# A change to a kernel

A Trainium2 kernel in raw Bass. Each change is traced through the code before it is run; then its result is given, and at the end why.

## The inputs

From the reference program:

~~~python
D_MODEL = 1024
BATCH = 1
SEQ = 512
DEPTH = 1
CHUNK = 64
Q_BLOCK = 128
HEAD_DIM = 64
H_DIFF = 4
H_FOX = 6
H_CHUNK = 6
N_PREV_CHUNKS = 8
REL_CLIP = 128
D_FF = 2816
CONV_WIDTH = 3
PLE_DIM = 256
EPS = 1e-6
NEG_INF = -1e30
W_DIFF = H_DIFF * HEAD_DIM
W_FOX = H_FOX * HEAD_DIM
W_CHUNK = H_CHUNK * HEAD_DIM
MIX_WIDTH = W_DIFF + W_FOX + W_CHUNK
IN_SIZES = (W_DIFF,) * 5 + (W_FOX,) * 3 + (H_FOX,) + (W_CHUNK,) * 3
IN_COLS = sum(IN_SIZES)
IN_SPLITS = tuple(int(c) for c in np.cumsum(IN_SIZES)[:-1])
ALIBI_SLOPES = tuple(2.0 ** (-8.0 * (h + 1) / H_DIFF) for h in range(H_DIFF))
SSD_EXPAND = 2
D_SSD = SSD_EXPAND * D_MODEL
SSD_HEADDIM = 64
SSD_HEADS = D_SSD // SSD_HEADDIM
SSD_GROUPS = 8
SSD_STATE = 128
SSD_CONV = 4
SSD_CHUNK = 128
D_XBC = D_SSD + 2 * SSD_GROUPS * SSD_STATE
POOL_WINDOWS = (2, 4, 8, 16)
POOL_GROUPS = len(POOL_WINDOWS)
D_POOL = D_MODEL
POOL_GDIM = D_POOL // POOL_GROUPS
N_BRANCHES = 2
N_EXPERTS = 64
TOP_K = 8
N_EXPERT_GROUPS = 8
def setup_inputs(seed=0):
    out = dict(first_inputs(seed))
    for name, value in second_inputs(seed + 1).items():
        if name != "x":
            out[name + "_2"] = value
    return out
def setup_inputs(seed=0):
    import zlib
    import numpy as np
    out = dict(_drawn_inputs(seed))
    spreads = {}
    factors = {'rel_bias': 3.892,
     'ln_ple': 3.96,
     'norm_mix_g_2': 6.093,
     'conv_b_2': 48.312,
     'D_skip_2': 64.0,
     'ssd_norm_g_2': 51.416,
     'pool_scale_2': 20.559,
     'final_norm_g_2': 7.783,
     'conv_b': 3.03,
     'norm_ffn_g_2': 8.0,
     'router_bias_2': 8.0}
    for name, (base, spread) in spreads.items():
        noise = np.random.default_rng([zlib.crc32(name.encode()), seed]).standard_normal(out[name].shape)
        drawn = base * np.exp(spread * noise) if base else spread * noise
        out[name] = __import__('jax').numpy.asarray(drawn.astype(out[name].dtype))
    for name, factor in factors.items():
        out[name] = (out[name] * factor).astype(out[name].dtype)
    return out
~~~

## The kernel

This version passes the check below. Parts that the changes do not touch are left out, as marked.

~~~python
import math
from contextlib import ExitStack
import concourse.bass as bass
from concourse import mybir
P = 128
T = 512
D = 1024
KD = D // P
TT = T // P
HD = 64
N_DIFF, N_FOX, N_CHUNK = 4, 6, 6
HEADS = N_DIFF + N_FOX + N_CHUNK
FF = 2816
FT = FF // P
# ... lines 15 to 19 left out
SH = 32
HPG = SH // SG
E = 64
EG = 8
# ... lines 24 to 43 left out
    return found, at
COLS, N_COLS = places(COLUMN_SIZES)
SHAPES, N_SHAPES = places(SHAPE_SIZES)
# ... lines 47 to 53 stand in the diff
MAX_BLOCKS = MAX_HALVES // 2
PAD_ROW = T
Y_ROWS = T + P
def two_blocks(nc, A, out_T, u_rows, y_rows):
# ... lines 58 to 63 left out
    with ctx:
# ... lines 65 to 67 left out
        def S(name):
            if name not in sems:
                sems[name] = ctx.enter_context(nc.semaphore(name))
            return sems[name]
# ... lines 72 to 84 left out
        arena_at = nc.sbuf_base
        arena = sb("arena", [P, RING + ARENA])
        banks = [ctx.enter_context(nc.psum_tensor(f"bank{i}", [P, 512], f32)) for i in range(8)]
        NORM = 7
        def lay(first, **shapes):
            made = {}
            for name, shape in shapes.items():
                n = 1
                for s in shape:
                    n *= s
                assert first + n <= RING + ARENA, (name, first + n - RING - ARENA)
                v = arena[:, first:first + n]
                if len(shape) == 2:
                    v = v.rearrange("p (a b) -> p a b", b=shape[1])
                if len(shape) == 3:
                    v = v.rearrange("p (a b c) -> p a b c", b=shape[1], c=shape[2])
                made[name] = v
                first += n
            made["end"] = first
            return made
        def col(name, i=0, n=1):
            return cols[:, COLS[name][0] + i:COLS[name][0] + i + n]
        def const(name):
            a, n = SHAPES[name]
            return shp[:, a:a + n]
        ident, ones, tri = const("ident"), const("ones"), const("tri")
# ... lines 111 to 118 left out
        EXP_A = small[0:SH, 188:189]
        NORM_INV = RECIP
        SQ_SUM = inv[:, 0, :]
# ... lines 122 to 132 stand in the diff
        def pt_slot(u):
            return sq[:, u % 8, :] if u % 8 < 4 else att["pt2"][:, u % 8 - 4, :]
        ffn = lay(RING, hid=(FT, T), cv=(6, T), sg=(2, T), ada=(2, T))
        split_at = arena_at + 4 * ffn["end"]
# ... lines 137 to 145 stand in the diff
        w_low = rounded("w_low", [P, NSLOT, PANEL], arena_at)
        w_low_flat = rounded("w_low_flat", [P, NSLOT * PANEL], arena_at)
        in2_high = rounded("in2_high", [P, 2, PANEL // 2], arena_at + 4 * 2 * PANEL)
        hid_low = rounded("hid_low", [P, FT, T], arena_at + 4 * RING)
# ... lines 150 to 164 left out
        late = lay(dtk["end"], gs=(16, T), tmp=(2, T), y_sq=(4, T))
        Y_SQ, Y_INV = late["y_sq"], sq[:, 2:4, :]
        late["end"] = dtk["end"] + 18 * T
        in2_x = [rounded(f"in2_x{k}", [P, T], at) for k, at in enumerate(
# ... lines 169 to 175 stand in the diff
        yn_high = [rounded("yn_high0", [P, 2, T], arena_at + 4 * (dtk["end"] + 16 * T)), rounded("yn_high1", [P, KD, T], hn_at)]
        br_high = rounded("br_high", [P, 4, D], arena_at + 4 * 2 * PANEL)
        pooled_low = rounded("pooled_low", [P, KD, T], arena_at + 4 * (RING + 16 * T))
        pooled_high = [rounded("pooled_high0", [P, 4, T], sq_at), rounded("pooled_high1", [P, 2, T], inv_at),
# ... lines 180 to 193 left out
        moe.update(lay(moe["end"], ssg=(2, FE), sup=(2, FE), shid=(2, FE), shT=(2, 2 * P), sc=(TT, E), ch=(TT, E), mk=(TT, E),
                       left=(TT, E), sel=(TT, E), start=(TT, E), best=(TT, E), gone=(TT, 4, EG), nb=(E,), bend=(E,),
# ... lines 196 to 206 left out
        PLAN_COLS, _ = places([(name, 1) for name in ("lane", "pos", "free", "pairs", "minus", "half", "back", "expert", "last",
# ... lines 208 to 210 left out
        def pcol(name):
            at, width = PLAN_COLS[name]
# ... lines 213 to 234 left out
        N_QK = 20
        PRODUCTS, _ = places([("z", N_QK + 3 * TT + 1), ("wo", KD), ("up", 2 * FT), ("down", 12), ("ple", 2 * KD),
                              ("x", 9), ("pool", KD), ("ssd", 6 * SG), ("gates", 16), ("ssd_out", 15 + KD),
                              ("pool_out", KD), ("wo2", KD), ("router", 1)])
        PRODUCTS = {name: first for name, (first, _) in PRODUCTS.items()}
        ACT_MADE = {name: n + 1 for n, name in enumerate(("lam_exp", "fg_ln", "c_act", "expA", "dt_ln", "dtp_done",
# ... lines 241 to 243 left out
        PREPARED = {"halved": 0, "lam_dot": 1, "subln": 3, "neg_lam": 4, "tables": 5}
        PANELS = []
        SLOT_OF, BEFORE, latest = [], [], [-1] * NSLOT
# ... lines 247 to 253 left out
        def add_panel(copies, semaphore, value, chosen=None, after=None):
            i = len(PANELS)
            s = latest.index(min(latest)) if chosen is None else chosen
            SLOT_OF.append(s)
            BEFORE.append([latest[s]] if after is None else after)
            if s < NSLOT:
                latest[s] = i
            PANELS.append(([(slot(i, w)[:, 0:b - a, d0:d0 + c1 - c0], rows(W, a, b, c0, c1))
                            for W, a, b, c0, c1, w, d0 in copies], semaphore, value))
            return i
# ... lines 264 to 281 stand in the diff
        for kind, *_ in Z_GROUPS:
            if kind == "qk":
                n_qk += 1
                Z_FREED.append((S("qk_done"), n_qk))
            else:
                n_v += 1
# ... lines 288 to 294 stand in the diff
        def add_ada_panel():
            m = len(ada_panels)
            ada_panels.append(add_panel(one(A["w_ada"], 0, KD, 512 * m, 512 * m + 512), S("ada_sum"), KD * (m + 1), ada_slot))
# ... lines 298 to 304 left out
        for half in range(2):
# ... lines 306 to 312 left out
        for half in range(2):
# ... lines 314 to 336 left out
        SSD_TILE, GATE_TILE = 9, 9 + 6 * SG
# ... lines 338 to 344 left out
        for half in range(2):
# ... lines 346 to 348 left out
        for half in range(2):
# ... lines 350 to 353 left out
        for i, (copies, _, _) in enumerate(PANELS):
            counted[SLOT_OF[i]] += 16 * len(copies)
            ARRIVED.append(counted[SLOT_OF[i]])
        W_UNITS, _ = places([("z", len(Z_PANELS)), ("wo", 4), ("up", FT), ("down", 12), ("ple", 4), ("in2", len(IN2_UNITS)),
                             ("br", 16), ("pool_out", 4), ("wo2", 4)])
        W_UNITS = {name: first for name, (first, _) in W_UNITS.items()}
        W_LOW, _ = places([("z", len(Z_PANELS)), ("wo", 4), ("up", FT), ("down", 12), ("ple", 4), ("in2", len(IN2_TILES)),
                           ("br", 16), ("pool_out", 4), ("wo2", 4)])
        W_LOW = {name: first for name, (first, _) in W_LOW.items()}
        def in2_part(u, of):
            n, width, _ = IN2_UNITS[u]
# ... lines 365 to 369 left out
        def in2_tile(j, of):
            u, i = IN2_TILES[j]
            c, width = IN2_UNITS[u][2][i]
            return in2_part(u, of)[:, :, c:c + width]
        def up_columns(pair, parts):
# ... lines 375 to 381 stand in the diff
            return w_high[:, pair % 2, :].rearrange("p (k t c) -> p k t c", t=2, c=P)
        def up_low(pair):
            return up_columns(pair, w_low[:, SLOT_OF[up_panels[pair // 2]], :].rearrange("p (k n) -> p k n", n=512))
        DOWN_UNITS = [(down_panels[3 * half + n], k0, k1, 4 * half + 2 * pair)
                      for half in range(2) for n, (k0, k1) in enumerate(DOWN_K) for pair in range(2)]
        def unit_weights(j, of):
            pn, k0, k1, t = DOWN_UNITS[j]
# ... lines 389 to 392 left out
        def square_weights(name, u, of):
            if of == "high":
                return {"wo": wo_w_high, "ple": ple_w_high}.get(name, late_w_high)[u % 2][:, :, :]
            pn = {"wo": wo_panel, "ple": gate_panel, "pool_out": bp_panel, "wo2": wo2_panel}[name] + u // 2
# ... lines 397 to 400 left out
        def br_weights(k, of):
            if of == "high":
                return br_high[:, (k + 2) % 4, :]
            pn = br_panel + k // 4
# ... lines 405 to 424 left out
        STEPS = HEADS // 2 * TT
        UNITS, MAPS, SCORED = [], [], []
        for v in range(STEPS):
            pair, qt = divmod(v, TT)
# ... lines 429 to 435 left out
            for half in range(2):
                UNITS.append((2 * pair + half, qt, len(MAPS), n))
                SCORED += [len(MAPS) - n * half + 2 * j + half + 1 for j in range(n)]
                MAPS += maps
# ... lines 440 to 446 stand in the diff
                whole = att["tab_chunk"][:, hh - N_DIFF - N_FOX, :]
            return whole[:, T - P * (qt + 1):T]
        block = ctx.enter_context(nc.Block())
        @block.sync
        def _(sp):
            for i, (copies, _, _) in enumerate(PANELS):
                if i == 1:
                    for k in range(4):
                        sp.wait_ge(S(f"x_in{k}"), 16)
# ... lines 456 to 461 stand in the diff
            sp.dma_start(moe["sgu"][:, :, 0:FE], A["ws_gate"].rearrange("(k p) n -> p k n", p=P)).then_inc(S("shared_in"), 16)
            sp.dma_start(moe["sgu"][:, :, FE:2 * FE], A["ws_up"].rearrange("(k p) n -> p k n", p=P)).then_inc(S("shared_in"), 16)
            sp.dma_start(moe["sdn"], A["ws_down"].rearrange("(k p) n -> p k n", p=P)).then_inc(S("shared_in"), 16)
# ... lines 465 to 468 left out
            def load(m, of, name, through, k, dst):
                e, lane, free = of
                if not (isinstance(m, int) and m == 0):
                    sp.wait_ge(S(f"{name}_in"), m * 16)
                sp.wait_ge(S(through), free)
                sp.nop(nofuse=True)
                sp.dma_start(dst[:, bass.ds(lane, 1), :].rearrange("p a f -> p (a f)"),
                             A[name][bass.ds(e, 1)].rearrange("a (p k) n -> p (a k n)", k=k)).then_inc(S(f"{name}_in"), 16)
# ... lines 477 to 514 left out
            sp.wait_ge(S("stored"), 16 * 2 * TT)
        @block.gpsimd
        def _(pool_eng):
            pool_eng.dma_start(cols[:, :], A["cols"]).then_inc(S("cols_in"), 16)
            first_tables, behind = SHAPES["dist"][0], SHAPES["inv_count"][0]
            for c0, c1 in ((0, first_tables), (behind, N_SHAPES)):
                pool_eng.dma_start(shp[:, c0:c1], A["shape_consts"][:, c0:c1]).then_inc(S("shp_in"), 16)
            pool_eng.wait_ge(S("shp_in"), 32)
            for k in range(4):
                pool_eng.wait_ge(S(f"x_in{k}"), 16)
            pool_eng.dma_start(shp[:, first_tables:behind], A["shape_consts"][:, first_tables:behind])\
                    .then_inc(S("shp_in"), 16)
            for pn in range(len(Z_PANELS)):
                pool_eng.wait_ge(S("w_high"), pn + 1)
# ... lines 529 to 535 stand in the diff
                for u in range(4):
                    pool_eng.wait_ge(S("w_high"), W_UNITS[name] + u + 1)
                    pool_eng.tensor_tensor(square_weights(name, u, "low"), square_weights(name, u, "whole"),
                                           square_weights(name, u, "high").bitcast(f32), ALU.subtract)\
                            .then_inc(S("w_low"), 1)
            low_weights("wo")
            for pair in range(FT):
                w = up_columns(pair, slot(up_panels[pair // 2], 512))
                pool_eng.wait_ge(S("w_high"), W_UNITS["up"] + pair + 1)
                pool_eng.tensor_tensor(up_low(pair), w, up_high(pair).bitcast(f32), ALU.subtract)\
                        .then_inc(S("w_low"), 1)
            for j in range(len(DOWN_UNITS)):
                pool_eng.wait_ge(S("w_high"), W_UNITS["down"] + j + 1)
                pool_eng.tensor_tensor(unit_weights(j, "low"), unit_weights(j, "whole"),
                                       unit_weights(j, "high").bitcast(f32), ALU.subtract).then_inc(S("w_low"), 1)
# ... lines 551 to 558 left out
                pool_eng.tensor_tensor(in2_tile(j, "low"), in2_tile(j, "whole"), in2_tile(j, "high").bitcast(f32),
                                       ALU.subtract).then_inc(S("w_low"), 1)
            for k in range(16):
                pool_eng.wait_ge(S("w_high"), W_UNITS["br"] + k + 1)
                pool_eng.tensor_tensor(br_weights(k, "low"), br_weights(k, "whole"), br_weights(k, "high").bitcast(f32),
                                       ALU.subtract).then_inc(S("w_low"), 1)
# ... lines 565 to 637 left out
        def _(pe):
# ... lines 639 to 661 left out
            def staged_product(t, tile, x_high, x_low, first):
                if t == 0:
                    for n in range(2):
                        out, w_high, w_low = tile(n)
                        high_pass(out, w_high, w_low, x_high,
                                  (lambda k: pe.wait_ge(S("x_high"), first + k + 1)) if n == 0 else None)
                out, w_high, w_low = tile(t)
# ... lines 669 to 672 left out
            def square_tile(name, bank_of):
                def tile(t):
                    high, low = (square_weights(name, t // 2, of)[:, :, P * (t % 2):P * (t % 2) + P] for of in ("high", "low"))
# ... lines 676 to 698 left out
            pe.wait_ge(S("shp_in"), 32)
# ... lines 700 to 702 left out
            pending = None
            def head_sum(j):
                pe.wait_ge(S("qk_sq"), j + 1)
                if j >= 2:
# ... lines 707 to 713 stand in the diff
                high, low = z_weights(pn, "high"), z_weights(pn, "low")
                bank = banks[t % 6]
                if kind == "v":
                    now = slice(c * P, (c + 1) * P)
# ... lines 718 to 724 left out
                ins.then_inc(S("product"), 1)
                if pending is not None:
                    head_sum(pending)
# ... lines 728 to 738 stand in the diff
                        hh, qt, first, n = UNITS[2 * v + half]
                        m = first + j
                        W = P * (qt + 1)
                        r = HD * half
# ... lines 743 to 748 stand in the diff
                                               att["qk"][r:r + HD, ki, 0:W], start=True, stop=not fox)
                        if not fox:
                            ins.then_inc(S("s_scores"), 1)
                if fox:
                    for half in range(2):
                        hh, qt, m, _ = UNITS[2 * v + half]
                        r, f = HD * half, hh - N_DIFF
                        nc.tensor.matmul(banks[m % 4][:, 0:W], ident[r:r + N_FOX, r + f:r + f + 1].to_broadcast([N_FOX, P]),
# ... lines 757 to 763 stand in the diff
                for kt in range(qt + 1):
                    ins = nc.tensor.transpose(banks[4 + u % 2][:, kt * P:(kt + 1) * P], probs[:, kt * P:(kt + 1) * P], ident)
                ins.then_inc(S("tr_ready"), 1)
            def values(v):
                pair, qt = divmod(v, TT)
# ... lines 769 to 774 stand in the diff
                        ins = nc.tensor.matmul(banks[6 + pair % 2][HD * half:HD * half + HD, qt * P:(qt + 1) * P],
                                               att["V"][:, kt, HD * hh:HD * hh + HD],
                                               pt_slot(2 * v + half)[:, kt * P:(kt + 1) * P], start=kt == 0, stop=kt == qt)
                ins.then_inc(S("o_ready"), 1)
            def sub_sums():
                pe.wait_ge(S("qk_sq"), N_QK + 2)
# ... lines 781 to 787 left out
            def sub_spread(i):
                pe.wait_ge(S("qk_inv"), N_QK + 1)
                if i == 1:
                    pe.wait_ge(S("qk_done"), N_QK + 1)
# ... lines 792 to 797 left out
            for v in range(STEPS + 4):
                if v < STEPS:
                    scores(v)
                if v >= 4:
# ... lines 802 to 810 stand in the diff
                    sub_spread(v - 14)
            for t in range(KD):
                pe.wait_ge(S("w_low"), W_LOW["wo"] + t // 2 + 1)
                if t >= 7:
                    pe.wait_ge(S("h_done"), t - 6)
                staged_product(t, square_tile("wo", lambda n: n % 7), lambda k: wo_x_high[:, k, :], lambda k: x_low[:, k, :],
                               KD).then_inc(S("product"), 1)
# ... lines 818 to 825 left out
            for i in range(2 * FT):
# ... lines 827 to 830 left out
                high, low = up_high(pair), up_low(pair)
# ... lines 832 to 859 left out
                            ins = nc.tensor.matmul(banks[t][:, :], unit_weights(0, "high")[:, k, P * t:P * t + P],
                                                   hid_low[:, k, :], start=False, stop=False)
# ... lines 862 to 880 left out
            def in2_product(j, out):
                pe.wait_ge(S("w_low"), W_LOW["in2"] + j + 1)
                high, low = in2_tile(j, "high"), in2_tile(j, "low")
# ... lines 884 to 886 left out
                high, low = in2_tile(n, "high"), in2_tile(n, "low")
# ... lines 888 to 921 left out
                high, low = in2_tile(SSD_TILE + i, "high"), in2_tile(SSD_TILE + i, "low")
# ... lines 923 to 1037 left out
                split_product(out, w_high, w_low, pooled_high_tile, lambda k: pooled_low[:, k, :]).then_inc(S("product"), 1)
# ... lines 1039 to 1107 left out
                nc.tensor.matmul(banks[3][:, 0:TT * E], const("before"), sel, start=True, stop=False)
# ... lines 1109 to 1234 left out
        def _(act):
# ... lines 1236 to 1238 left out
            def z_high_part(pn):
                if pn < len(Z_PANELS):
                    panel_here(act, pn)
                    if pn >= 2:
                        act.wait_ge(S("product"), PRODUCTS["z"] + z_panel_end[pn - 2])
                    nc.scalar.activation(z_weights(pn, "high"), z_weights(pn, "whole"), ACT.Copy)\
                      .then_inc(S("w_high"), 1)
# ... lines 1246 to 1258 left out
            def shifted(name, first):
                for k in range(KD):
                    act.wait_ge(S("norm_mul"), KD * (NORMS[name] - NORMS["n4"]) + k + 1)
                    nc.scalar.activation(hn[:, k, :], hn[:, k, :], ACT.Identity,
                                         bias=mod[:, first + k:first + k + 1]).then_inc(S("norm_out"), 1)
# ... lines 1264 to 1268 left out
            def rounded_tiles(name, out):
                for k in range(KD):
                    act.wait_ge(S("norm_out"), KD * NORM_OUT[name] + k + 1)
                    nc.scalar.activation(out[:, k, :], hn[:, k, :], ACT.Copy).then_inc(S("x_high"), 1)
            z_high_part(1)
            rounded_tiles("n1", z_x_high)
            act.wait_ge(S("prepared"), PREPARED["lam_dot"] + 2)
            nc.scalar.activation(LAM_EXP, LAM_DOT, ACT.Exp).then_inc(S("act_made"), 1)
            j = rooted = 0
            def head_root():
                nonlocal rooted
                if rooted < j:
                    act.wait_ge(S("qk_sum"), rooted + 1)
                    if rooted >= 2:
# ... lines 1283 to 1289 stand in the diff
                bank = banks[t % 6]
                if kind == "qk":
                    if j >= 4:
                        act.wait_ge(S("qk_sum"), j - 3)
                    nc.scalar.activation(sq[:, j % 4, :], bank[:, :], ACT.Square).then_inc(S("qk_sq"), 1)
                    head_root()
# ... lines 1296 to 1322 stand in the diff
                W = P * (UNITS[u][1] + 1)
# ... lines 1324 to 1329 stand in the diff
                nc.scalar.activation(hn[:, pair, :], banks[6 + pair % 2][:, :], ACT.Copy).then_inc(S("o_done"), 1)
            def high_weights(name, u, *free):
# ... lines 1332 to 1337 left out
            def round_heads(pair):
                act.wait_ge(*((S("qk_done"), N_QK + pair + 1) if pair < N_DIFF // 2 else (S("o_done"), pair + 1)))
                nc.scalar.activation(wo_x_high[:, pair, :], hn[:, pair, :], ACT.Copy).then_inc(S("x_high"), 1)
            for v in range(STEPS + 4):
                if v < STEPS:
                    exponentials(2 * v)
                    exponentials(2 * v + 1)
# ... lines 1345 to 1356 stand in the diff
                    for i in range(2):
                        nc.scalar.activation(inv[:, i, :], hn[:, i, :], ACT.Square).then_inc(S("qk_sq"), 1)
                if v == 13:
                    act.wait_ge(S("qk_sum"), N_QK + 1)
                    nc.scalar.activation(SUB_INV, banks[SUB_BANK][:, 0:16], ACT.Sqrt, bias=EPS_COLUMN).then_inc(S("qk_root"), 1)
# ... lines 1362 to 1387 left out
            for p in range(FT):
                for part in range(2):
# ... lines 1390 to 1394 left out
                    nc.scalar.activation(ffn["cv"][:, i % 6, :], banks[i % 6][:, :], ACT.Identity,
                                         scale=col("conv_w", 2 * 2 * FT + ch), bias=col("conv_b", ch))\
# ... lines 1397 to 1698 left out
        def _(dve):
# ... lines 1700 to 1706 left out
            def step(ins):
                counted_step(ins)
                steps_done()
# ... lines 1710 to 1728 left out
            nc.vector.tensor_scalar(col("conv_w2", 0, 5 * 32), col("conv_w2", 0, 5 * 32), 0.5, None, ALU.mult)\
              .then_inc(S("prepared"), 1)
            for i in range(2):
                nc.vector.tensor_tensor_reduce(out=inv[:, 1, 64 * i:64 * i + 64], in0=col("lam", 128 * i, 64),
                                               in1=col("lam", 128 * i + 64, 64), scale=1.0, scalar=0.0,
                                               op0=ALU.mult, op1=ALU.add, accum_out=LAM_DOT[:, i:i + 1])\
                  .then_inc(S("prepared"), 1)
            nc.vector.tensor_scalar(SUBLN, col("subln"), 1.0 - LAM_INIT, None, ALU.mult).then_inc(S("prepared"), 1)
            for k in range(1, 6):
                add_squares("n1", k)
            apply_norm("n1", lambda k: col("ln_mix", k), "out")
            low_parts(z_x_high, 0)
# ... lines 1741 to 1748 stand in the diff
                    dve.wait_ge(S("qk_inv"), j + 1)
                    nc.vector.scalar_tensor_tensor(att["qk"][:, j, :], banks[t % 6][:, :],
# ... lines 1751 to 1771 stand in the diff
                    tab = att["tab_chunk"][:, f, :]
                    nc.vector.scalar_tensor_tensor(tab, tab, 8.0, const("chunked"), ALU.mult, ALU.add)\
                      .then_inc(S("prepared"), 1)
                dve.wait_ge(S("prepared"), PREPARED["tables"] + N_DIFF + N_CHUNK)
# ... lines 1776 to 1788 stand in the diff
            def probabilities(u):
                hh, qt, m, n = UNITS[u]
# ... lines 1791 to 1797 stand in the diff
                    nc.vector.tensor_scalar(part, part, r, None, ALU.mult).then_inc(S("probs_done"), 1)
                    return
                if u >= 2:
# ... lines 1801 to 1807 stand in the diff
                nc.vector.scalar_tensor_tensor(hn[:, i, :], hn[:, i, :], SUBLN, banks[SUB_BANK][:, :], ALU.mult, ALU.mult)\
                  .then_inc(S("qk_done"), 1)
            def heads_low(pair):
                dve.wait_ge(S("x_high"), KD + pair + 1)
                nc.vector.tensor_tensor(x_low[:, pair, :], hn[:, pair, :], wo_x_high[:, pair, :].bitcast(f32), ALU.subtract)\
                  .then_inc(S("x_low"), 1)
# ... lines 1814 to 1819 stand in the diff
                if u in (2 * 15, 2 * 16):
                    sub_normed(u // 2 - 15)
# ... lines 1822 to 1854 left out
            for i in range(2 * FT):
                p, part = divmod(i, 2)
# ... lines 1857 to 2158 left out
            step(nc.vector.scalar_tensor_tensor(pcol("half"), pcol("lane"), pcol("fourth"), pcol("pos"), ALU.mult, ALU.add))
# ... lines 2160 to 2358 left out
    feed, A = {}, {}
    for name, a in arrays.items():
        feed[f"in_{name}"] = np.ascontiguousarray(a)
        A[name] = nc.dram_tensor(f"in_{name}", a.shape, mybir.dt.from_np(a.dtype), kind="ExternalInput").ap()
# ... lines 2363 to 2368 left out
~~~

## The check

Each version is built for the chip and then run in the instruction-level simulator with its race detector on. The run must end, and the outputs must be finite and agree with the reference within bounds. A version can fail by a data race, a semaphore race, a deadlock, NaN or inf, wrong values, a read of memory that it has not written, or a refusal by the build. The simulator fills memory that was never written with NaN and refuses most reads of bytes that still belong to an earlier tile.

## Change 1, to the kernel above

~~~diff
--- before.py
+++ after.py
@@ -47,7 +47,7 @@
 NSLOT = 3
 PANEL = KD * 512
 RING = NSLOT * PANEL
-ARENA = 25640
+ARENA = 25648
 TOP = 8
 HALF_ROWS = P // 2
 MAX_HALVES = 2 * P // 2
@@ -122,11 +122,21 @@
         def squares_in(name, k):
             return 5 * NORMS[name] + k
         SUMS = {name: 3 * n for n, name in enumerate(("n1", "n2", "n3", "n4", "n5", "n6"))}
-        att = lay(RING, qk=(20, T), V=(TT, D), tab_diff=(N_DIFF, T), tab_chunk=(N_CHUNK, T),
-                  F8=(T,), t=(6, T), pt2=(TT, T))
+        att = lay(RING, qk=(20, T), V=(TT, D), tab_chunk=(N_CHUNK, T))
         TABLES = RING + 20 * T + TT * D
-        F8_AT = TABLES + (N_DIFF + N_CHUNK) * T
-        fgt = lay(F8_AT - 2 * T, x=(T,), l=(T,))
+        F8_AT = TABLES + 10 * T
+        Z_HIGH_AT = F8_AT + T
+        PT2_AT = Z_HIGH_AT + KD * (N_FOX * HD + N_FOX)
+        att.update(lay(F8_AT, F8=(T,)))
+        att.update(lay(PT2_AT, pt2=(TT, T)))
+        att.update(lay(PANEL + KD * N_CHUNK * HD, tab_diff=(2, T)))
+        assert PANEL + KD * N_CHUNK * HD + 2 * T <= 2 * PANEL
+        fgt = lay(PT2_AT + 2 * T, x=(T,), l=(T,))
+        T_AT = [KD * N_CHUNK * HD, KD * N_CHUNK * HD + T, F8_AT - 2 * T, F8_AT - T,
+                2 * PANEL + KD * (N_FOX * HD + N_FOX), PT2_AT + TT * T]
+        assert T_AT[1] + T <= PANEL and T_AT[4] + T <= 3 * PANEL and T_AT[5] + T <= RING + ARENA
+        def t_tile(m):
+            return arena[:, T_AT[m % 6]:T_AT[m % 6] + T]
         NORMED = inv
         SUB_INV = small[:, 172:188]
         SUB_BANK = 7
@@ -137,9 +147,9 @@
         def rounded(name, shape, at):
             return nc.alloc_sbuf_tensor_at(name, shape, f32r, offset=at)
         z_x_high = rounded("z_x_high", [P, KD, T], arena_at + 4 * TABLES)
-        z_w_high = [rounded("z_w_high0", [P, KD * (N_FOX * HD + N_FOX)], arena_at + 4 * (F8_AT + T)),
-                    rounded("z_w_high1", [P, KD * 2 * P], arena_at + 4 * (F8_AT + T + KD * (N_FOX * HD + N_FOX)))]
-        assert F8_AT + T + KD * (N_FOX * HD + N_FOX) + KD * 2 * P <= RING + ARENA
+        z_w_high = [rounded("z_w_high0", [P, KD * (N_FOX * HD + N_FOX)], arena_at + 4 * Z_HIGH_AT),
+                    rounded("z_w_high1", [P, KD * 2 * P], arena_at + 4 * PT2_AT),
+                    rounded("z_w_high2", [P, KD * N_CHUNK * HD], arena_at + 4 * PANEL)]
         x_high = rounded("x_high", [P, KD, T], split_at)
         w_high = rounded("w_high", [P, 2, 2 * KD * P], split_at + 4 * KD * T)
         x_low = rounded("x_low", [P, KD, T], hn_at)
@@ -169,7 +179,7 @@
             [shp_at + 4 * SHAPES[name][0] for name in ("dist", "causal", "chunked")] +
             [sq_at, sq_at + 4 * T, arena_at + 4 * ssd["end"], inv_at + 4 * T, inv_at])]
         wo_x_high = rounded("wo_x_high", [P, KD, T], arena_at + 4 * RING)
-        wo_w_high = [rounded("wo_w_high0", [P, KD, 2 * P], arena_at + 4 * TABLES),
+        wo_w_high = [rounded("wo_w_high0", [P, KD, 2 * P], arena_at + 4 * Z_HIGH_AT),
                      rounded("wo_w_high1", [P, KD, 2 * P], arena_at + 4 * (RING + 20 * T))]
         ple_x_high = rounded("ple_x_high", [P, KD, T], arena_at + 4 * ple["end"])
         yn_low = rounded("yn_low", [P, 16, T], arena_at + 4 * RING)
@@ -264,18 +274,22 @@
         def one(W, k0, k1, c0, c1):
             return [(W, k0, k1, c0, c1, c1 - c0, 0)]
         Z_PANELS = [(0, 256), (256, 512), (512, 768), (768, 1024), (1024, 1280), (1280, 1536), (1536, 1792),
-                    (1792, 2048), (2048, 2438), (2438, 2694), (2694, 2950), (2950, 3206), (3206, 3590)]
-        V_PANELS = {4: (0, N_DIFF * HD), 8: (256, N_FOX * HD), 12: (640, N_CHUNK * HD)}
-        FORGET_PANEL = 8
+                    (1792, 2048), (2438, 2694), (2694, 2950), (2950, 3206), (2048, 2438), (3206, 3590)]
+        V_PANELS = {4: (0, N_DIFF * HD), 11: (256, N_FOX * HD), 12: (640, N_CHUNK * HD)}
+        FORGET_PANEL = 11
         Z_GROUPS = []
         for pn, (c0, c1) in enumerate(Z_PANELS):
             if pn in V_PANELS:
-                Z_GROUPS += [("v", pn, tt, V_PANELS[pn][1]) for tt in range(TT)]
                 if pn == FORGET_PANEL:
                     Z_GROUPS.append(("fg", pn, V_PANELS[pn][1], N_FOX))
+                Z_GROUPS += [("v", pn, tt, V_PANELS[pn][1]) for tt in range(TT)]
             else:
                 Z_GROUPS += [("qk", pn, c, P) for c in range(0, c1 - c0, P)]
             add_panel(one(A["w_in"], 0, KD, c0, c1), S("product"), PRODUCTS["z"] + len(Z_GROUPS))
+        FORGET = [kind for kind, *_ in Z_GROUPS].index("fg")
+        LATE_V = FORGET + 1
+        assert len(Z_GROUPS) - LATE_V == N_DIFF // 2 * TT
+        FORGET_BANK, LATE_V_BANK = 3, 7
         QK_GAIN = [0, 0, 0, 0, 1, 1, 1, 1, 2, 2, 2, 3, 3, 3, 4, 4, 4, 5, 5, 5]
         Z_FREED = []
         n_qk = n_v = 0
@@ -288,7 +302,8 @@
                 Z_FREED.append((S("v_done"), n_v))
         wo_panel = len(PANELS)
         for half in range(2):
-            add_panel(one(A["w_out"], 0, KD, 512 * half, 512 * half + 512), S("product"), PRODUCTS["wo"] + 4 * half + 4)
+            add_panel(one(A["w_out"], 0, KD, 512 * half, 512 * half + 512), S("product"), PRODUCTS["wo"] + 4 * half + 4,
+                      1 + half, [len(Z_PANELS) - 1])
         up_panels, ada_panels, down_panels = [], [], []
         mlp_slots = sorted(range(NSLOT), key=lambda s: latest[s])
         ada_slot = mlp_slots.pop()
@@ -375,7 +390,7 @@
             return parts.rearrange("p k (t c) -> p k t c", t=2)[:, :, :, P * (pair % 2):P * (pair % 2) + P]
         def z_weights(pn, of):
             n = Z_PANELS[pn][1] - Z_PANELS[pn][0]
-            v = {"whole": arena[:, SLOT_OF[pn] * PANEL:(SLOT_OF[pn] + 1) * PANEL], "high": z_w_high[pn % 2],
+            v = {"whole": arena[:, SLOT_OF[pn] * PANEL:(SLOT_OF[pn] + 1) * PANEL], "high": z_w_high[2 if pn == len(Z_PANELS) - 1 else (pn + 1) % 2],
                  "low": w_low[:, SLOT_OF[pn], :]}[of]
             return v[:, 0:KD * n].rearrange("p (k n) -> p k n", n=n)
         def up_high(pair):
@@ -440,7 +455,7 @@
         UNIT_OF = [u for u, (_, _, _, n) in enumerate(UNITS) for _ in range(n)]
         def table(hh, qt):
             if hh < N_DIFF:
-                whole = att["tab_diff"][:, hh, :]
+                whole = att["tab_diff"][:, hh % 2, :]
             elif hh < N_DIFF + N_FOX:
                 whole = const("causal")
             else:
@@ -456,6 +471,10 @@
                 for j in BEFORE[i]:
                     if j >= 0:
                         sp.wait_ge(PANELS[j][1], PANELS[j][2])
+                if i == wo_panel:
+                    sp.wait_ge(S("t_done"), N_DIFF * 2 * TT)
+                if i == wo_panel + 1:
+                    sp.wait_ge(S("tr_ready"), len(UNITS))
                 for dst, src in copies:
                     sp.dma_start(dst, src).then_inc(S(f"panel_in_slot{SLOT_OF[i]}"), 16)
             sp.wait_ge(S("mixed"), 3 * KD)
@@ -529,7 +548,6 @@
                 pool_eng.tensor_tensor(z_weights(pn, "low"), z_weights(pn, "whole"), z_weights(pn, "high").bitcast(f32),
                                        ALU.subtract).then_inc(S("w_low"), 1)
             pool_eng.wait_ge(S("product"), PRODUCTS["z"] + len(Z_GROUPS))
-            pool_eng.wait_ge(S("F_done"), 2)
             for f in range(N_CHUNK):
                 pool_eng.dma_start(att["tab_chunk"][:, f, :], A["rel_rows"][f]).then_inc(S("rel_in"), 16)
             def low_weights(name):
@@ -707,7 +725,7 @@
                     pe.wait_ge(S("qk_root"), j - 1)
                 nc.tensor.matmul(banks[6 + j % 2][:, :], const("ones_h"), sq[:, j % 4, :], start=True,
                                  stop=True).then_inc(S("qk_sum"), 1)
-            for t, (kind, pn, c, width) in enumerate(Z_GROUPS):
+            for t, (kind, pn, c, width) in enumerate(Z_GROUPS[:FORGET]):
                 pe.wait_ge(S("w_low"), pn + 1)
                 if t >= 6:
                     pe.wait_ge(*Z_FREED[t - 6])
@@ -728,11 +746,31 @@
                     pending = None
                 if kind == "qk":
                     pending, j = j, j + 1
-            if pending is not None:
-                head_sum(pending)
+            def late_part(t, k0, k1):
+                kind, pn, c, width = Z_GROUPS[t]
+                high, low = z_weights(pn, "high"), z_weights(pn, "low")
+                now = slice(c * P, (c + 1) * P)
+                for k in range(k0, k1):
+                    for n, (w, x) in enumerate(((high, z_x_high), (high, x_low), (low, z_x_high))):
+                        if kind == "fg":
+                            out, left, right = banks[FORGET_BANK][0:width, :], w[:, k, c:c + width], x[:, k, :]
+                        else:
+                            out, left, right = banks[LATE_V_BANK][:, 0:width], x[:, k, now], w[:, k, 0:width]
+                        ins = nc.tensor.matmul(out, left, right, start=k == n == 0, stop=k == KD - 1 and n == 2)
+                if k1 == KD:
+                    ins.then_inc(S("product"), 1)
+            pe.wait_ge(S("w_low"), FORGET_PANEL + 1)
+            pe.wait_ge(*Z_FREED[FORGET - 3])
+            late_part(FORGET, 0, 3)
+            head_sum(pending)
+            late_part(FORGET, 3, KD)
             pe.wait_ge(S("qk_done"), N_QK)
-            pe.wait_ge(S("v_done"), len(Z_GROUPS) - N_QK)
-            pe.wait_ge(S("F_done"), 2)
+            def late_values(v, k0, k1):
+                if v < len(Z_GROUPS) - LATE_V:
+                    if k0 == 0:
+                        pe.wait_ge(S("w_low"), Z_GROUPS[LATE_V + v][1] + 1)
+                        pe.wait_ge(S("v_done"), TT + 1 + v)
+                    late_part(LATE_V + v, k0, k1)
             def scores(v):
                 for j in range(UNITS[2 * v][3]):
                     for half in range(2):
@@ -743,6 +781,10 @@
                         fox = N_DIFF <= hh < N_DIFF + N_FOX
                         if m >= 4:
                             pe.wait_ge(S("t_done"), m - 3)
+                        if m == FORGET_BANK:
+                            pe.wait_ge(S("v_done"), TT + 1)
+                        if m == N_DIFF * 2 * TT:
+                            pe.wait_ge(S("F_done"), 2)
                         out = banks[m % 4][:, 0:W]
                         qi, ki = MAPS[m]
                         ins = nc.tensor.matmul(out, att["qk"][r:r + HD, qi, P * qt:P * qt + P],
@@ -757,7 +799,7 @@
                                          att["F8"][r:r + N_FOX, 0:W], start=False, stop=True).then_inc(S("s_scores"), 1)
             def transposes(u):
                 hh, qt, m, n = UNITS[u]
-                probs = NORMED[:, u % 2, :] if n == 2 else att["t"][:, m % 6, :]
+                probs = NORMED[:, u % 2, :] if n == 2 else t_tile(m)
                 pe.wait_ge(S("probs_done"), u + 1)
                 if u >= 2:
                     pe.wait_ge(S("pt_done"), u - 1)
@@ -769,6 +811,8 @@
                 pe.wait_ge(S("pt_done"), 2 * v + 2)
                 if qt == 0 and pair >= 2:
                     pe.wait_ge(S("o_done"), pair - 1)
+                if qt == 0 and pair == 1:
+                    pe.wait_ge(S("v_done"), len(Z_GROUPS) - N_QK)
                 for kt in range(qt + 1):
                     for half in range(2):
                         hh = 2 * pair + half
@@ -802,9 +846,13 @@
                     if v - 4 == 3 * TT:
                         pe.wait_ge(S("qk_done"), N_QK + 2)
                     values(v - 4)
+                late_values(v, 0, 4)
                 if 2 <= v < STEPS + 2:
                     transposes(2 * (v - 2))
+                late_values(v, 4, 6)
+                if 2 <= v < STEPS + 2:
                     transposes(2 * (v - 2) + 1)
+                late_values(v, 6, KD)
                 if v == 12:
                     sub_sums()
                 if v in (14, 15):
@@ -1283,7 +1331,7 @@
                         act.wait_ge(S("qk_done"), rooted - 1)
                     root(inv[:, rooted % 2, :], banks[6 + rooted % 2]).then_inc(S("qk_root"), 1)
                     rooted += 1
-            for t, (kind, pn, c, width) in enumerate(Z_GROUPS):
+            for t, (kind, pn, c, width) in enumerate(Z_GROUPS[:FORGET]):
                 if pn >= 1 and t == z_panel_end[pn - 1]:
                     z_high_part(pn + 1)
                 act.wait_ge(S("product"), PRODUCTS["z"] + t + 1)
@@ -1296,27 +1344,34 @@
                     j += 1
                     continue
                 head_root()
-                if kind == "v":
-                    v0 = V_PANELS[pn][0]
-                    nc.scalar.activation(att["V"][:, c, v0:v0 + width], bank[:, 0:width], ACT.Copy)\
-                      .then_inc(S("v_done"), 1)
-                else:
-                    nc.scalar.activation(fgt["x"][0:N_FOX, :], bank[0:N_FOX, :], ACT.Identity,
-                                         bias=col("fgate")[0:N_FOX, :]).then_inc(S("v_done"), 1)
-                    act.wait_ge(S("v_done"), 2 * TT + 1)
-                    nc.scalar.activation(fgt["l"][0:N_FOX, :], fgt["x"][0:N_FOX, :], ACT.Abs)\
-                      .then_inc(S("act_step"), 1)
-                    act.wait_ge(S("act_step"), 1)
-                    nc.scalar.activation(fgt["l"][0:N_FOX, :], fgt["l"][0:N_FOX, :], ACT.Exp, scale=-1.0)\
-                      .then_inc(S("act_step"), 1)
-                    act.wait_ge(S("act_step"), 2)
-                    nc.scalar.activation(fgt["l"][0:N_FOX, :], fgt["l"][0:N_FOX, :], ACT.Ln, bias=1.0)\
-                      .then_inc(S("act_made"), 1)
+                v0 = V_PANELS[pn][0]
+                nc.scalar.activation(att["V"][:, c, v0:v0 + width], bank[:, 0:width], ACT.Copy)\
+                  .then_inc(S("v_done"), 1)
+            head_root()
+            z_high_part(len(Z_PANELS) - 1)
+            act.wait_ge(S("product"), PRODUCTS["z"] + FORGET + 1)
+            nc.scalar.activation(fgt["x"][0:N_FOX, :], banks[FORGET_BANK][0:N_FOX, :], ACT.Identity,
+                                 bias=col("fgate")[0:N_FOX, :]).then_inc(S("v_done"), 1)
+            act.wait_ge(S("v_done"), TT + 1)
+            nc.scalar.activation(fgt["l"][0:N_FOX, :], fgt["x"][0:N_FOX, :], ACT.Abs)\
+              .then_inc(S("act_step"), 1)
+            act.wait_ge(S("act_step"), 1)
+            nc.scalar.activation(fgt["l"][0:N_FOX, :], fgt["l"][0:N_FOX, :], ACT.Exp, scale=-1.0)\
+              .then_inc(S("act_step"), 1)
+            act.wait_ge(S("act_step"), 2)
+            nc.scalar.activation(fgt["l"][0:N_FOX, :], fgt["l"][0:N_FOX, :], ACT.Ln, bias=1.0)\
+              .then_inc(S("act_made"), 1)
+            def late_v_copied(v):
+                kind, pn, c, width = Z_GROUPS[LATE_V + v]
+                act.wait_ge(S("product"), PRODUCTS["z"] + LATE_V + v + 1)
+                v0 = V_PANELS[pn][0]
+                nc.scalar.activation(att["V"][:, c, v0:v0 + width], banks[LATE_V_BANK][:, 0:width], ACT.Copy)\
+                  .then_inc(S("v_done"), 1)
             def exponentials(u):
                 hh, qt, first, n = UNITS[u]
                 for m in range(first, first + n):
                     act.wait_ge(S("t_done"), m + 1)
-                    buf = att["t"][:, m % 6, 0:P * (qt + 1)]
+                    buf = t_tile(m)[:, 0:P * (qt + 1)]
                     nc.scalar.activation(buf, buf, ACT.Exp, bias=NEG_MAX[:, m:m + 1], scale=-1.0,
                                          accum_out=ROW_SUM[:, m:m + 1]).then_inc(S("e_done"), 1)
             def transposed(u):
@@ -1324,6 +1379,8 @@
                 act.wait_ge(S("tr_ready"), u + 1)
                 if u >= 8:
                     act.wait_ge(S("o_ready"), (u - 8) // 2 + 1)
+                if u == 6:
+                    act.wait_ge(S("F_done"), 2)
                 nc.scalar.activation(pt_slot(u)[:, 0:W], banks[4 + u % 2][:, 0:W], ACT.Copy).then_inc(S("pt_done"), 1)
             def heads_out(pair):
                 act.wait_ge(S("o_ready"), TT * pair + TT)
@@ -1345,12 +1402,14 @@
                 if 2 <= v < STEPS + 2:
                     transposed(2 * (v - 2))
                     transposed(2 * (v - 2) + 1)
+                if v < len(Z_GROUPS) - LATE_V:
+                    late_v_copied(v)
                 if v >= 4 and v % TT == TT - 1:
                     pair = v // TT - 1
                     heads_out(pair)
                     if pair > N_DIFF // 2:
                         round_heads(pair)
-                if v == 10:
+                if v == 14:
                     high_weights("wo", 0)
                 if v == 11:
                     act.wait_ge(S("o_done"), N_DIFF // 2)
@@ -1741,8 +1800,18 @@
             dve.wait_ge(S("act_made"), ACT_MADE["lam_exp"])
             nc.vector.tensor_scalar(NEG_LAM, LAM_EXP[:, 1:2], LAM_EXP[:, 0:1], LAM_INIT, ALU.subtract,
                                     ALU.subtract).then_inc(S("prepared"), 1)
+            dve.wait_ge(S("shp_in"), 48)
+            def diff_tables(pair):
+                if pair == 1:
+                    dve.wait_ge(S("t_done"), 4 * TT)
+                for i in range(2):
+                    nc.vector.tensor_scalar(att["tab_diff"][:, i, :], const("dist"),
+                                            8.0 * 2.0 ** (-2.0 * (2 * pair + i + 1)), None, ALU.mult)\
+                      .then_inc(S("prepared"), 1)
+                dve.wait_ge(S("prepared"), PREPARED["tables"] + 2 * pair + 2)
+            diff_tables(0)
             j = 0
-            for t, (kind, *_) in enumerate(Z_GROUPS):
+            for t, (kind, *_) in enumerate(Z_GROUPS[:FORGET]):
                 if kind == "qk":
                     dve.wait_ge(S("qk_root"), j + 1)
                     nc.vector.reciprocal(inv[:, j % 2, :], inv[:, j % 2, :]).then_inc(S("qk_inv"), 1)
@@ -1751,21 +1820,15 @@
                                                    col("qk_gain", QK_GAIN[j]), inv[:, j % 2, :], ALU.mult,
                                                    ALU.mult).then_inc(S("qk_done"), 1)
                     j += 1
-                if kind == "fg":
-                    dve.wait_ge(S("act_made"), ACT_MADE["fg_ln"])
-                    x, l = fgt["x"][0:N_FOX, :], fgt["l"][0:N_FOX, :]
-                    step(nc.vector.scalar_tensor_tensor(x, x, 0.0, l, ALU.min, ALU.subtract))
-                    step(nc.vector.tensor_tensor_scan(l, ones[0:N_FOX, 0:1].to_broadcast([N_FOX, T]), x, 0.0, ALU.mult,
-                                                      ALU.add))
-                    for half in range(2):
-                        nc.vector.tensor_scalar(att["F8"][HD * half:HD * half + N_FOX, :], l, -8.0, None, ALU.mult)\
-                          .then_inc(S("F_done"), 1)
-            dve.wait_ge(S("shp_in"), 48)
-            dve.wait_ge(S("product"), PRODUCTS["z"] + len(Z_GROUPS))
-            for i in range(N_DIFF):
-                nc.vector.tensor_scalar(att["tab_diff"][:, i, :], const("dist"), 8.0 * 2.0 ** (-2.0 * (i + 1)), None,
-                                        ALU.mult).then_inc(S("prepared"), 1)
-            dve.wait_ge(S("prepared"), PREPARED["tables"] + N_DIFF)
+            def forget_sums():
+                dve.wait_ge(S("act_made"), ACT_MADE["fg_ln"])
+                x, l = fgt["x"][0:N_FOX, :], fgt["l"][0:N_FOX, :]
+                step(nc.vector.scalar_tensor_tensor(x, x, 0.0, l, ALU.min, ALU.subtract))
+                step(nc.vector.tensor_tensor_scan(l, ones[0:N_FOX, 0:1].to_broadcast([N_FOX, T]), x, 0.0, ALU.mult,
+                                                  ALU.add))
+                for half in range(2):
+                    nc.vector.tensor_scalar(att["F8"][HD * half:HD * half + N_FOX, :], l, -8.0, None, ALU.mult)\
+                      .then_inc(S("F_done"), 1)
             def chunk_tables():
                 dve.wait_ge(S("rel_in"), 16 * N_CHUNK)
                 for f in range(N_CHUNK):
@@ -1776,13 +1839,11 @@
             def logits(u):
                 hh, qt, first, n = UNITS[u]
                 W = P * (qt + 1)
-                if hh == N_DIFF and qt == 0:
-                    chunk_tables()
                 for m in range(first, first + n):
                     dve.wait_ge(S("s_scores"), SCORED[m])
                     if m >= 6:
                         dve.wait_ge(S("probs_done" if UNITS[UNIT_OF[m - 6]][3] == 2 else "tr_ready"), UNIT_OF[m - 6] + 1)
-                    nc.vector.tensor_tensor_reduce(out=att["t"][:, m % 6, 0:W], in0=banks[m % 4][:, 0:W],
+                    nc.vector.tensor_tensor_reduce(out=t_tile(m)[:, 0:W], in0=banks[m % 4][:, 0:W],
                                                    in1=table(hh, qt), scale=-0.125, scalar=3.0e38, op0=ALU.add,
                                                    op1=ALU.min, accum_out=NEG_MAX[:, m:m + 1])\
                       .then_inc(S("t_done"), 1)
@@ -1791,7 +1852,7 @@
                 W = P * (qt + 1)
                 r = RECIP[:, 2 * (u % 2):2 * (u % 2) + n]
                 out = NORMED[:, u % 2, 0:W]
-                part = att["t"][:, m % 6, 0:W]
+                part = t_tile(m)[:, 0:W]
                 dve.wait_ge(S("e_done"), m + n)
                 step(nc.vector.reciprocal(r, ROW_SUM[:, m:m + n]))
                 if n == 1:
@@ -1801,7 +1862,7 @@
                     dve.wait_ge(S("tr_ready"), u - 1)
                 step(nc.vector.tensor_scalar(r[:, 1:2], r[:, 1:2], NEG_LAM, None, ALU.mult))
                 step(nc.vector.tensor_scalar(out, part, r[:, 0:1], None, ALU.mult))
-                nc.vector.scalar_tensor_tensor(out, att["t"][:, (m + 1) % 6, 0:W], r[:, 1:2], out, ALU.mult,
+                nc.vector.scalar_tensor_tensor(out, t_tile(m + 1)[:, 0:W], r[:, 1:2], out, ALU.mult,
                                                ALU.add).then_inc(S("probs_done"), 1)
             def sub_normed(i):
                 dve.wait_ge(S("qk_sum"), N_QK + i + 2)
@@ -1814,6 +1875,12 @@
             dve.wait_ge(S("prepared"), PREPARED["neg_lam"] + 1)
             dve.wait_ge(S("prepared"), PREPARED["subln"] + 1)
             for u in range(len(UNITS) + 2):
+                if u == 2:
+                    forget_sums()
+                if u == 2 * TT:
+                    diff_tables(1)
+                if u == 2 * 13:
+                    chunk_tables()
                 if u == 2 * 14:
                     dve.wait_ge(S("qk_root"), N_QK + 1)
                     nc.vector.reciprocal(SUB_INV, SUB_INV).then_inc(S("qk_inv"), 1)
~~~

### Trace

1. The hunks in order.
   - ARENA grows by 8 floats.
   - `att` is laid out anew, with `t_tile` at scattered places and `tab_diff` cut to two heads.
   - `z_w_high` gains a third buffer, and `wo_w_high0` moves to `Z_HIGH_AT`.
   - Fox V and forget columns become panel 11, with "fg" first.
   - `FORGET` and `LATE_V` are defined, with PSUM banks 3 and 7.
   - The wo panels get slots 1 and 2 and new SP waits (`t_done`, `tr_ready`).
   - `z_weights` picks buffers by the new rule, and `table` uses `hh % 2`.
   - Pool drops its `F_done` wait.
   - PE splits the last 9 products into `late_part`, with waits moved to `m == 3`, `m == 32` and pair 1.
   - ACT gets `late_v_copied`, a wait at `u == 6`, and wo high at v == 14.
   - DVE gets `diff_tables`, `forget_sums`, and `chunk_tables` at u == 26.

2. Addresses in floats: PANEL 4096, RING 12288, TABLES 26624, F8_AT 31744, Z_HIGH_AT 32256, PT2_AT 32256+3120 = 35376. `pt2` ends at 37424. T_AT is 3072, 3584, 30720, 31232, 11312, 37424. The last tile ends at 37936, which equals RING+ARENA = 12288+25648. Every assert holds. The growth is 32 bytes a partition.

3. Groups: panels 0-3 give 8 qk, panel 4 gives 4 v, and panels 5-10 give 12 qk. So FORGET = 24, LATE_V = 25 and the length is 33. The assert 33-25 = 8 = 2*4 holds, and `PRODUCTS["z"]` has 20+12+1 = 33. The qk columns keep their order, so QK_GAIN and MAPS still match.

4. Do t tiles or tables hit live panels? Panel i sits in slot i%3. Slot 0 ends with panel 12 (3072 floats), and tiles 0 and 1 start at 3072. Slot 2 ends with panel 11 (3120), and tile 4 starts at 8192+3120 = 11312. Slot 1 holds panels of 2048 floats. `z_w_high2` covers 4096..7168 and `tab_diff` covers 7168..8192. `z_x_high` ends at 30720, where tile 2 starts. `z_w_high1` ends at 37424, where tile 5 starts. The tiles and `tab_diff` are disjoint from all of these.

5. Is `z_w_high2` written over panel 10 while that is read? `z_high_part(12)` waits for `z_panel_end[10]`, so PE has finished panel 10, and Pool's low part came before PE's use. Panel 11 uses buffer (11+1)%2 = 0, which holds 3120 floats, and panel 10 uses buffer 1. Closed.

6. The wo panels: slot 1 waits for product 33 and `t_done` 32. The differential maps number 4*4*2 = 32, so `tab_diff` is dead. Slot 2 waits for `tr_ready` = all units, so tile 4 is dead. Could an up panel overwrite tiles 0 and 1 in slot 0? Its own wait names only panel 12, but SP issues in list order behind the `tr_ready` wait, so all tile reads are over. Before the change, min(latest) gave slots 1 and 2 too, so `mlp_slots` keeps its order.

7. Bank 3: FORGET waits for `Z_FREED[21]`, the last group with t%6 == 3. That is `qk_done` 18, and roots 0..18 are issued inside ACT's loop, so it arrives. Head 19 needs `head_sum`, which follows `late_part(24,0,3)`. That part needs `w_low` 12, from ACT's `z_high_part(11)` at the start of panel 10. No cycle results. Scores v = 0 run m = 0, 2, 1, 3, and m == 3 waits for `v_done` 5, after ACT's bank read. Later uses wait on `t_done`.

8. Bank 7: head 19 is finished by `qk_done` 20. Late value v waits for `v_done` 5+v, which ACT's previous copy raises. The first `values` use of bank 7 is pair 1 at v = 8, and it waits for 33-20 = 13. Pair 0 uses bank 6. The Trainium skill's bank × quadrant rule for engines is met, because each hand-over is by semaphore. The interleaved transposes go to banks 4 and 5, so no second start clears bank 7's written bits during accumulation.

9. Is there a circular wait in the pipeline? At v = 1 PE waits for `v_done` 6, from ACT after `exponentials(0)` and `exponentials(1)`. Those need DVE logits 0 and 1, which rest on scores(0), already issued. DVE at u = 2 waits for `fg_ln`, which ACT makes before any exponential. For v = 7 the same holds one step behind. ACT's v = 14 wait for the wo panel needs only `t_done` 32 and product 33, both earlier.

10. Late products still read `x_low`, which is `hn`. The first `hn` write is `heads_out(0)` at ACT v = 7, and `late_v_copied(7)` precedes it and waits for product 33. That order closes the overwrite.

11. `fgt` x and l cover 36400..37424, which are `pt2` slots 2 and 3, for u%8 = 6 and 7. `transposed(6)` waits for `F_done` 2. Their earlier content, `z_w_high1`, is finished once product FORGET+1 is seen. F8 at 31744 is written before m == 32 waits for `F_done` 2. Own-engine steps keep their waits: `v_done` 5 is 4 copies plus fg.

12. Tables: `prepared` counts 5 before, 7 after pair 0, 9 after pair 1 and 15 after chunk, and the waits match (the last is 5+10). `diff_tables(1)` at u = 8 waits for `t_done` 16, which is 8 units of 2 maps. The slopes use 2*pair+i+1 and `table` reads `hh % 2`, so heads 2 and 3 are right. `tab_chunk` at 26624..29696 lies over `z_x_high`; Pool's DMA waits for product 33, and `fgt` no longer touches it, so dropping `F_done` is sound. Chunk heads start at u = 40, after u = 26.

13. `wo_w_high0` at 32256..34304 replaces dead `z_w_high0` when ACT writes it at v = 14. Does the next stage write there early? `ffn["end"]` is 28672, so `x_high` is 28672..32768 and `w_high` starts at 32768. Both overlap it, where the old place, 26624..28672, did not. `x_high` follows a norm that needs all wo tiles. When ACT writes the first `w_high` pair is in lines left out, so that question stays open.

14. Forecast: the riskiest printed new access is `heads_out(0)` over `x_low`, closed by `late_v_copied(7)`. The remaining doubt is a data race between the first up weights and `wo_w_high0`, which no printed line shows. A pass is expected.

Verdict before the run: it passes the check (chance of passing: 77 in 100).

### Result

The version failed with a data race.

~~~text
RaceCondition: Single-core race (core 0)
WRITE(w_high_54) without proper synchronization with prior op READ(wo_w_high0_75) which is PE instruction #1404, but this WRITE is only synchronized with PE instructions through #1396.
Prior Instruction I-3099 :  PE Matmult out=[dt.float32@bank5_set:[[512, 128], [1, 512]]] in=[dt.float32r@x_low_55_set+1024:[[4096, 128], [1, 512]], dt.float32r@wo_w_high0_75_set+640:[[2048, 128], [1, 128]]] start_tensor_calc=False stop_tensor_calc=False tile_size=(128, 128) tile_position=(0, 0) 
Current Instruction I-10151 : ACT Activation wait:S[panel_in_slot0]>=112 out=[dt.float32r@w_high_54_set:[[4096, 128], [1, 2048]]] in=[dt.float32@arena_set:[[37936, 128], [256, 16], [1, 128]], 0, 1, 0] func=ActivationFunctionType.Copy  update:S[w_high]++1
~~~

## Trying a fix

Step 13 left this fault open: ACT's `w_high` write meets PE #1404's read of `wo_w_high0`, but is ordered only through PE #1396. Separate addresses are needed. `TABLES` becomes safe if `tab_chunk` moves to `Z_HIGH_AT`; no printed line issues the first up weights, so none offers a wait.

~~~diff
--- before.py
+++ after.py
@@ -123,5 +123,5 @@
             return 5 * NORMS[name] + k
         SUMS = {name: 3 * n for n, name in enumerate(("n1", "n2", "n3", "n4", "n5", "n6"))}
-        att = lay(RING, qk=(20, T), V=(TT, D), tab_chunk=(N_CHUNK, T))
+        att = lay(RING, qk=(20, T), V=(TT, D))
         TABLES = RING + 20 * T + TT * D
         F8_AT = TABLES + 10 * T
@@ -129,4 +129,5 @@
         PT2_AT = Z_HIGH_AT + KD * (N_FOX * HD + N_FOX)
         att.update(lay(F8_AT, F8=(T,)))
+        att.update(lay(Z_HIGH_AT, tab_chunk=(N_CHUNK, T)))
         att.update(lay(PT2_AT, pt2=(TT, T)))
         att.update(lay(PANEL + KD * N_CHUNK * HD, tab_diff=(2, T)))
@@ -180,5 +181,5 @@
             [sq_at, sq_at + 4 * T, arena_at + 4 * ssd["end"], inv_at + 4 * T, inv_at])]
         wo_x_high = rounded("wo_x_high", [P, KD, T], arena_at + 4 * RING)
-        wo_w_high = [rounded("wo_w_high0", [P, KD, 2 * P], arena_at + 4 * Z_HIGH_AT),
+        wo_w_high = [rounded("wo_w_high0", [P, KD, 2 * P], arena_at + 4 * TABLES),
                      rounded("wo_w_high1", [P, KD, 2 * P], arena_at + 4 * (RING + 20 * T))]
         ple_x_high = rounded("ple_x_high", [P, KD, T], arena_at + 4 * ple["end"])
~~~

`wo_w_high0` returns to 26624..28672, below `x_high` and `w_high`; ACT's `late_v_copied(7)` has seen product 33, so `z_x_high` is dead there. `tab_chunk` takes 32256..35328 inside dead `z_w_high0`, after Pool's wait for product 33. Its last reads precede ACT's final exponentials, hence likely the up weights. No space is added. A later fault hidden by the first is the main risk, and a small one. Chance of passing: 88 in 100.

The patched version passed the check.

The run confirms the pair of moves, which it tested only together; the patched version was not run on a chip. The patch cures the fault by place and adds no wait. "Separate addresses are needed" is too strong: a wait for the last `wo` reader of `wo_w_high0` before the first write of `w_high` would also do, in lines left out. The forecast's "hence likely the up weights" rests on those lines, but the order can be shown without them. SP issues the up panels behind its wait for `tr_ready` at `len(UNITS)`, and the message shows the first `w_high` write waiting for such a panel in slot 0, so every read of `tab_chunk` is over by then.

## Why change 1 failed

The rule comes from the message: a write needs an order behind the last read of the same bytes, and the wait on the panel's arrival carries only the waits that SP made before that load, none of which covers the last `wo` reads. Before the change place protected these lines: `wo_w_high0` ended exactly at `split_at`. The Trainium skill's "The Big Picture" also calls unsynchronised access by independent engines a real hazard, so a chip could multiply by overwritten weights (not run).

The trace in hindsight. Step 13 found the right collision but closed only its `x_high` half and left `w_high` open. Step 14 named this very race and still forecast a pass, treating an unproven order as likely.

The printed code leaned the other way. Up weights come from `arena` through `up_panels`, and rounding them depends on neither the norm nor `wo` results. Before the change `w_high` shared no bytes with either `wo_w_high` buffer (26624..28672 and 22528..24576), so those buffers gave its writer no reason to wait for the last `wo` tiles. The diff changes the address but adds no ACT wait for it, and PE still reads buffer 0 for tiles 4 and 5.

Step 13 also did not reduce the overlap to rows: only k = 2 and above of `wo_w_high0` lie in `w_high`. The addresses in step 2, and step 12's finding that `tab_chunk` is loaded only after product 33, hold; the patched version rests on both.

To carry over. When a change moves a buffer onto bytes that a later phase's buffer uses, require that later writer to be ordered, for instance by a wait of its own or through a chain of waits, behind the moved buffer's last reader. If the old placement was disjoint and neither the diff nor the existing waits give that order, count the overlap as a probable race, especially for weights prefetched independently of results.
